# Attention softmax: fused scaling and running row minimum in the score reads, with new waits for the exponentials

A Trainium2 kernel in raw Bass, reviewed for correctness before it was run.

## The reference

~~~python
import math
import jax, jax.numpy as jnp
from jax import lax
import numpy as np
D_MODEL = 1024
BATCH = 1
SEQ = 2048
DEPTH = 1
CHUNK = 64
Q_BLOCK = 128
A_HEADS = 4
A_DH = D_MODEL // 16
B_HEADS = 8
B_DH = D_MODEL // 16
IDX_HEADS = 16
IDX_DH = 64
TOPK_MAX = 256
D_FF = 4 * D_MODEL
EPS = 1e-6
D_MIX = A_HEADS * 2 * A_DH + B_HEADS * B_DH
IN_SIZES = (A_HEADS * 2 * A_DH, A_HEADS * 2 * A_DH, A_HEADS * 2 * A_DH,
            B_HEADS * B_DH, B_DH, B_DH,
            IDX_HEADS * IDX_DH, IDX_DH, IDX_HEADS)
N_IN = sum(IN_SIZES)
kernel_name = "hybrid_diffattn_dsa_adaln_block"
def rmsnorm(x, g):
    xf = x.astype(jnp.float32)
    y = xf * lax.rsqrt(jnp.mean(xf * xf, axis=-1, keepdims=True) + EPS)
    return y.astype(x.dtype) * g
def alibi_slopes(n):
    return jnp.asarray(2.0 ** (-8.0 * np.arange(1, n + 1, dtype=np.float32) / n), dtype=jnp.float32)
def chunk_allowed(q_pos, k_pos):
    return k_pos[None, :] < (q_pos[:, None] // CHUNK + 1) * CHUNK
def split_columns(proj):
    offsets = []
    acc = 0
    for size in IN_SIZES[:-1]:
        acc += size
        offsets.append(acc)
    return jnp.split(proj, offsets, axis=-1)
def diff_attention_block(q1, q2, k1, k2, v, lam, lam_init, subln_g, q_pos, slopes):
    L = k1.shape[1]
    k_pos = jnp.arange(L, dtype=jnp.int32)
    dist = jnp.abs(q_pos[:, None] - k_pos[None, :]).astype(jnp.float32)
    bias = jnp.where(chunk_allowed(q_pos, k_pos)[None],
                     -slopes[:, None, None] * dist[None], -jnp.inf)
    scale = A_DH ** -0.5
    s1 = jnp.einsum('bqhd,bkhd->bhqk', q1, k1).astype(jnp.float32) * scale + bias
    s2 = jnp.einsum('bqhd,bkhd->bhqk', q2, k2).astype(jnp.float32) * scale + bias
    attn = jax.nn.softmax(s1, axis=-1) - lam.astype(jnp.float32) * jax.nn.softmax(s2, axis=-1)
    o = jnp.einsum('bhqk,bkhv->bqhv', attn.astype(v.dtype), v)
    o = rmsnorm(o, subln_g) * (1.0 - lam_init)
    return o.reshape(o.shape[0], o.shape[1], -1)
def dsa_block(q, k, v, q_idx, k_idx, w_idx, q_pos, slopes, topk):
    L = k.shape[1]
    k_pos = jnp.arange(L, dtype=jnp.int32)
    rel = jax.nn.relu(jnp.einsum('bqhd,bkd->bqhk', q_idx, k_idx))
    score = jnp.einsum('bqh,bqhk->bqk', w_idx, rel).astype(jnp.float32)
    score = jnp.where(chunk_allowed(q_pos, k_pos)[None], score, -jnp.inf)
    kk = min(topk, L)
    top_val, top_idx = lax.top_k(score, kk)
    valid = top_val > -jnp.inf
    k_sel = jax.vmap(lambda kb, ib: kb[ib])(k, top_idx)
    v_sel = jax.vmap(lambda vb, ib: vb[ib])(v, top_idx)
    logits = jnp.einsum('bqhd,bqkd->bhqk', q, k_sel).astype(jnp.float32) * (B_DH ** -0.5)
    dist = jnp.abs(q_pos[None, :, None] - top_idx).astype(jnp.float32)
    logits = logits - slopes[None, :, None, None] * dist[:, None]
    logits = jnp.where(valid[:, None], logits, -jnp.inf)
    p = jax.nn.softmax(logits, axis=-1)
    o = jnp.einsum('bhqk,bqkd->bqhd', p.astype(v_sel.dtype), v_sel)
    return o.reshape(o.shape[0], o.shape[1], -1)
def setup_inputs(seed: int = 0) -> dict:
    key = jax.random.key(seed)
    ks = jax.random.split(key, 16)
    nrm = jax.random.normal
    f32 = jnp.float32
    return {
        "x": nrm(ks[0], (BATCH, SEQ, D_MODEL), f32),
        "c": nrm(ks[1], (BATCH, D_MODEL), f32),
        "norm1_g": 1.0 + 0.02 * nrm(ks[2], (DEPTH, D_MODEL), f32),
        "norm2_g": 1.0 + 0.02 * nrm(ks[3], (DEPTH, D_MODEL), f32),
        "w_ada": nrm(ks[4], (DEPTH, D_MODEL, 6 * D_MODEL), f32) * D_MODEL ** -0.5,
        "b_ada": 0.02 * nrm(ks[5], (DEPTH, 6 * D_MODEL), f32),
        "w_in": nrm(ks[6], (DEPTH, D_MODEL, N_IN), f32) * D_MODEL ** -0.5,
        "lam_q1": 0.1 * nrm(ks[7], (DEPTH, A_DH), f32),
        "lam_k1": 0.1 * nrm(ks[8], (DEPTH, A_DH), f32),
        "lam_q2": 0.1 * nrm(ks[9], (DEPTH, A_DH), f32),
        "lam_k2": 0.1 * nrm(ks[10], (DEPTH, A_DH), f32),
        "subln_g": 1.0 + 0.02 * nrm(ks[11], (DEPTH, 2 * A_DH), f32),
        "w_out": nrm(ks[12], (DEPTH, D_MIX, D_MODEL), f32) * D_MIX ** -0.5,
        "w_ff1": nrm(ks[13], (DEPTH, D_MODEL, D_FF), f32) * D_MODEL ** -0.5,
        "w_ff2": nrm(ks[14], (DEPTH, D_FF, D_MODEL), f32) * D_FF ** -0.5,
        "final_g": 1.0 + 0.02 * nrm(ks[15], (D_MODEL,), f32),
    }
def reference(x, c, norm1_g, norm2_g, w_ada, b_ada, w_in, lam_q1, lam_k1, lam_q2, lam_k2,
              subln_g, w_out, w_ff1, w_ff2, final_g):
    B, S, _ = x.shape
    topk = min(TOPK_MAX, S // 4)
    slopes_a = alibi_slopes(A_HEADS)
    slopes_b = alibi_slopes(B_HEADS)
    pos = jnp.arange(S, dtype=jnp.int32)
    cond = jax.nn.silu(c)
    for l in range(DEPTH):
        lam_init = 0.8 - 0.6 * math.exp(-0.3 * l)
        mod = jnp.einsum('bd,de->be', cond, w_ada[l]) + b_ada[l]
        sh1, sc1, g1, sh2, sc2, g2 = [m[:, None, :] for m in jnp.split(mod, 6, axis=-1)]
        h = rmsnorm(x, norm1_g[l]) * (1.0 + sc1) + sh1
        proj = jnp.einsum('bsd,de->bse', h, w_in[l])
        aq, ak, av, bq, bk, bv, iq, ik, iw = split_columns(proj)
        aq = aq.reshape(B, S, A_HEADS, 2, A_DH)
        ak = ak.reshape(B, S, A_HEADS, 2, A_DH)
        av = av.reshape(B, S, A_HEADS, 2 * A_DH)
        bq = bq.reshape(B, S, B_HEADS, B_DH)
        iq = iq.reshape(B, S, IDX_HEADS, IDX_DH)
        iw = iw * (IDX_HEADS * IDX_DH) ** -0.5
        lam = (jnp.exp(jnp.sum(lam_q1[l] * lam_k1[l])) - jnp.exp(jnp.sum(lam_q2[l] * lam_k2[l]))
               + lam_init)
        blocks = []
        for i in range(S // Q_BLOCK):
            q0, q_end = i * Q_BLOCK, (i + 1) * Q_BLOCK
            q_pos = pos[q0:q_end]
            oa = diff_attention_block(aq[:, q0:q_end, :, 0], aq[:, q0:q_end, :, 1],
                                      ak[:, :q_end, :, 0], ak[:, :q_end, :, 1], av[:, :q_end],
                                      lam, lam_init, subln_g[l], q_pos, slopes_a)
            ob = dsa_block(bq[:, q0:q_end], bk[:, :q_end], bv[:, :q_end],
                           iq[:, q0:q_end], ik[:, :q_end], iw[:, q0:q_end],
                           q_pos, slopes_b, topk)
            blocks.append(jnp.concatenate([oa, ob], axis=-1))
        mix = jnp.concatenate(blocks, axis=1)
        x = x + g1 * jnp.einsum('bsm,md->bsd', mix, w_out[l])
        h2 = rmsnorm(x, norm2_g[l]) * (1.0 + sc2) + sh2
        ff = jnp.einsum('bsf,fd->bsd',
                        jnp.square(jax.nn.relu(jnp.einsum('bsd,df->bsf', h2, w_ff1[l]))), w_ff2[l])
        x = x + g2 * ff
    return rmsnorm(x, final_g)
_drawn_inputs = setup_inputs
def setup_inputs(seed=0):
    import zlib
    import numpy as np
    out = dict(_drawn_inputs(seed))
    spreads = {}
    factors = {'norm2_g': 10.555,
     'lam_q1': 37.576,
     'lam_k1': 59.432,
     'lam_q2': 33.307,
     'lam_k2': 53.107,
     'subln_g': 7.725,
     'final_g': 7.947}
    for name, (base, spread) in spreads.items():
        noise = np.random.default_rng([zlib.crc32(name.encode()), seed]).standard_normal(out[name].shape)
        drawn = base * np.exp(spread * noise) if base else spread * noise
        out[name] = __import__('jax').numpy.asarray(drawn.astype(out[name].dtype))
    for name, factor in factors.items():
        out[name] = (out[name] * factor).astype(out[name].dtype)
    return out
~~~

## The kernel before

This version passed the check below.

Parts that the change does not touch are left out, as marked.

~~~python
import math
from contextlib import ExitStack
import concourse.bass as bass
from concourse import mybir
F32 = mybir.dt.float32
F32R = mybir.dt.float32r
I32 = mybir.dt.int32
U8 = mybir.dt.uint8
I8 = mybir.dt.int8
ALU = mybir.AluOpType
ACT = mybir.ActivationFunctionType
AX = mybir.AxisListType
P = 128
SEQ = 2048
DM = 1024
KT = DM // P
FF = 4 * DM
NB = SEQ // P
GT = 512
NG = SEQ // GT
DH = 64
A_HEADS, B_HEADS, I_HEADS = 4, 8, 16
N_IN = 3280
CT = (N_IN + P - 1) // P
LAST_COLS = N_IN - (CT - 1) * P
R_AQ, R_AK, R_AV, R_BQ, R_BK, R_BV, R_IQ, R_IK, R_IW = 0, 512, 1024, 1536, 2048, 2112, 2176, 3200, 3264
TOPK = min(256, SEQ // 4)
EPS = 1e-6
LAM_INIT = 0.8 - 0.6 * math.exp(0.0)
BIG = 1e30
SLOPE_A = [2.0 ** (-8.0 * (h + 1) / A_HEADS) for h in range(A_HEADS)]
SLOPE_B = [2.0 ** (-8.0 * (h + 1) / B_HEADS) for h in range(B_HEADS)]
IW_SCALE = (I_HEADS * DH) ** -0.5
TOPK_ROUNDS = 24
SHIFT_EXP = -12.0 * math.log(2.0)
SCH = 1024
QU = 3
TR = 3
PT = 3
INDEX_LATENCY, INDEX_SLACK = 0.15, 0.12
REST_FROM, REST_PACE, REST_LOAD, ROUNDS = 102.09, 1.0, 9.0, 0.2
INDEX_PLACES = dict(evac=50.6, evac_lo=49.92, relu=-1.01, mm=-1.08, index=-1.64, add=0.48, chain0=0.58, lo=-0.51, chain1=0.76,
                    keep=-1.78, split=-1.67)
ATT_LATENCY, ATT_SLACK = 0.15, 0.07
SCORES_AHEAD = 0.32
PLACES = dict(read=-0.51, exp=1.08, pv=0.17, backed=-3.5, score=-0.1, combine=0.22, bias=0.65, turn=-0.05, turned=0.81,
              back=1.09, out=-0.5, search=0.19, keep=-3.36)
SEARCHES, ROUND = {12: 81.4, 13: 70.4, 14: 65.5, 15: 77.7}, 0.42
INDEX_TILES = [17, 18, 19, CT - 1, 20, 21, 22, 23, 24]
assert sorted(INDEX_TILES) == list(range(R_IQ // P, CT))
SPLIT = 12
def bc(ap, n=P):
    return ap.partition_broadcast(n)
class Scratch:
    def __init__(self, nc):
        def t(name, shape):
            return nc.dram_tensor("dram_" + name, shape, F32, kind="Internal").ap()
# ... lines 58 to 61 left out
        self.masks = nc.dram_tensor("dram_masks", [NB, P, SEQ], U8, kind="Internal").ap()
# ... lines 63 to 67 left out
class Keep:
    def __init__(self, nc, ctx):
        def sb(name, shape, dt=F32):
            return ctx.enter_context(nc.sbuf_tensor(name, shape, dt))
# ... lines 72 to 84 left out
def index_projection(nc, keep, scr, x, w_in, ht_hi, ht_lo, xt_first, ada_first, lamt, w_early, rest, c, norm1_g, norm2_g, w_ada, b_ada,
                     lam_q1, lam_k1, lam_q2, lam_k2):
    EC = 6 * DM // GT
    FIRST_CHUNKS = (2, 3, 0, 1)
    CHUNKS = FIRST_CHUNKS + tuple(range(4, EC))
    KH = KT // 2
    B_SH1, B_SC1, B_G1, B_SH2, B_SC2, B_G2 = range(0, 6 * KT, KT)
    VEC, TURNED = 64, 256
# ... lines 93 to 95 left out
    TG = GT // P
    EV = 2
    WS = 3
    PB = 3
    EARLY = 3
    ADA_FROM = EARLY * NG - 2
    NI = len(INDEX_TILES)
# ... lines 103 to 105 left out
    with ExitStack() as ctx:
        def sb(name, shape, dt=F32):
            return ctx.enter_context(nc.sbuf_tensor(name, shape, dt))
        def sem(name):
            return ctx.enter_context(nc.semaphore(name))
# ... lines 111 to 133 left out
        tps = ctx.enter_context(nc.psum_tensor("tps", [P, 4, GT], F32))
        ps = ctx.enter_context(nc.psum_tensor("ps", [P, PB, GT], F32))
        cps = ctx.enter_context(nc.psum_tensor("col_psum", [P, GT], F32))
# ... lines 137 to 191 left out
        with nc.Block(no_gpsimd_drain=True) as block:
# ... lines 193 to 256 left out
            def _(act):
# ... lines 258 to 275 left out
                def squares(g, tiles):
# ... lines 277 to 279 left out
                    for t in tiles:
                        if g or t:
                            act.wait_ge(s_ss, g * TG + t)
                        nc.scalar.activation(junk(g), xt(g)[:, t, :], ACT.Square,
                                             accum_out=ss[:, g * TG + t:g * TG + t + 1]).then_inc(s_ss, 1)
                def root(g):
                    act.wait_ge(s_var, g + 1)
                    cols = slice(g * TG, (g + 1) * TG)
                    nc.scalar.activation(rstd[:, cols], rstd[:, cols], ACT.Sqrt).then_inc(s_std, 1)
                def first_parts(g, ks):
                    for k in ks:
                        n = g * KT + k
                        if k % 2:
# ... lines 293 to 296 left out
                            nc.scalar.activation(u[:, 1, :], tps[:, k % 4, :], ACT.Identity, bias=keep.cols[:, 1, k:k + 1],
                                                 scale=keep.cols[:, 0, k:k + 1]).then_inc(s_uo, 1)
                        act.wait_ge(s_uo if k % 2 else s_ue, n // 2 + 1)
                        nc.scalar.activation(ht_hi[:, g, k, :], u[:, k % 2, :], ACT.Copy).then_inc(s_hh, 1)
                act.wait_ge(s_c, 16)
                nc.scalar.activation(ecol[:], ccol[:], ACT.Exp, scale=-1.0).then_inc(s_exp, 1)
                act.wait_ge(s_lam, 2)
                nc.scalar.activation(lams[:, 2:4], lams[:, 0:2], ACT.Exp).then_inc(s_exp, 1)
                squares(0, range(TG))
                split_w(0)
                root(0)
                act.wait_ge(s_rstd, 1)
                for t in range(TG):
                    nc.scalar.activation(xt(0)[:, t, :], xt(0)[:, t, :], ACT.Copy, scale=rstd[:, t:t + 1]).then_inc(s_xn, 1)
                split_w(1)
                split_w(2)
# ... lines 313 to 339 left out
            def _(dve):
# ... lines 341 to 385 left out
                nc.vector.memset(gcol[:], 0.0).then_inc(s_ones, 1)
                nc.vector.memset(scale[0:DH], 1.0).then_inc(s_sc, 1)
                nc.vector.memset(scale[DH:P], IW_SCALE).then_inc(s_sc, 1)
                dve.wait_ge(s_exp, 1)
                then(nc.vector.tensor_scalar(ecol[:], ecol[:], 1.0, None, ALU.add))
                then(nc.vector.reciprocal(ecol[:], ecol[:]))
                then(nc.vector.tensor_tensor(cond[:], ccol[:], ecol[:], ALU.mult))
                def lambdas():
                    dve.wait_ge(s_lin, 64)
                    for n in range(2):
                        nc.vector.tensor_tensor_reduce(out=lamj[:], in0=lamt[:, 2 * n, :], in1=lamt[:, 2 * n + 1, :],
                                                       scale=1.0, scalar=0.0, op0=ALU.mult, op1=ALU.add,
                                                       accum_out=lams[:, n:n + 1]).then_inc(s_lam, 1)
                        dve.wait_ge(s_lam, n + 1)
                def variance(g):
# ... lines 401 to 534 left out
REST_TILES = list(range(INDEX_TILES[0]))
FULL_TILES = range(R_AV // P, R_AV // P + 4)
IQU = 2
FIRST_LOADS, FIRST_WEIGHTS = 10.0, 6.0
# ... lines 539 to 663 left out
def indexing(nc, keep, scr, w_in, ht_hi, ht_lo, rest, before):
# ... lines 665 to 673 left out
    with ExitStack() as ctx:
        def sb(name, shape, dt=F32):
            return ctx.enter_context(nc.sbuf_tensor(name, shape, dt))
        def sem(name):
            return ctx.enter_context(nc.semaphore(name))
# ... lines 679 to 692 left out
        sps = ctx.enter_context(nc.psum_tensor("isps", [P, 2, SCH], F32))
        ps = ctx.enter_context(nc.psum_tensor("r_ps", [P, 4, GT], F32))
# ... lines 695 to 716 left out
        TK_NT, TK_N, TK_G, TK_R, TK_LO, TK_HI, TK_NEED, TK_T = range(8)
        iw_rows = [ranks[n][0:I_HEADS, 0:SEQ - 2 * P] for n in (1, 2)]
        with nc.Block(no_gpsimd_drain=True) as block:
# ... lines 720 to 828 left out
            def _(act):
                before.wait(act)
                for job in plan:
# ... lines 832 to 837 left out
                    elif job.kind == "count" and job.on_act:
# ... lines 839 to 842 left out
                        nc.scalar.activation(below[:, q, 0:length].bitcast(I8), ranks[job.k % 3][:, 0:length], ACT.Sign,
                                             bias=tk[:, q, TK_NT:TK_NT + 1],
                                             accum_out=tk[:, q, TK_N:TK_N + 1]).then_inc(s_cnt[q], 1)
                    elif job.kind == "split":
                        act.wait_ge(s_w, 16 * job.n)
# ... lines 848 to 863 left out
            def _(dve):
# ... lines 865 to 869 left out
                before.wait(dve)
                nc.vector.memset(scale[:], 1.0).then_inc(s_sc, 1)
                dve.wait_ge(s_sc, 1)
                for h in range(A_HEADS):
# ... lines 874 to 888 left out
                for job in plan:
# ... lines 890 to 894 left out
                    if job.kind == "add":
# ... lines 896 to 905 left out
                        else:
                            dve.wait_ge(s_acc, job.n - job.chunks + 1)
                            nc.vector.scalar_tensor_tensor(out=dst, in0=got, scalar=w, in1=dst,
                                                           op0=ALU.mult, op1=ALU.add).then_inc(s_acc, 1)
# ... lines 910 to 927 left out
                    elif job.kind == "count" and not job.on_act:
                        dve.wait_ge(s_thr[q], job.marks)
                        nc.vector.tensor_scalar(below[:, q, 0:length], row, col(TK_T), None,
                                                ALU.is_ge, ALU.add, accum_out=col(TK_N)).then_inc(s_cnt[q], 1)
                    elif job.kind == "judge":
                        counts[q] += 1
# ... lines 934 to 971 left out
def values(nc, keep, scr, late, block, va, vb):
    TG = GT // P
    with ExitStack() as ctx:
        def sb(name, shape, dt=F32):
            return ctx.enter_context(nc.sbuf_tensor(name, shape, dt))
        def sem(name):
            return late.enter_context(nc.semaphore(name))
# ... lines 979 to 983 left out
        ps = ctx.enter_context(nc.psum_tensor("v_psum", [P, 4, GT], F32))
        ps2 = ctx.enter_context(nc.psum_tensor("w_psum", [P, 4, GT], F32))
# ... lines 986 to 1029 left out
SETS = FF // 2 // P
WOPS = 8
RING = 4
def output_mlp(nc, keep, scr, late, block, done, x, subln_g, w_out, w_ff1, w_ff2, final_g, out):
    FIRST, LAST = -2, NB + 1
    LOOP, LOOP_END = 4, NB - 8
    HALF = SEQ // 2
    HF = FF // 2
    D2 = DM // 2
    KH = KT // 2
    NS = 2 * SETS
    PER = NS // 2
    PAIRS = HF // (2 * P)
    STAGES = (P_A11, P_S1, P_S2, P_A12, P_S3, P_S4, P_A22)
    NT = HALF // P
    B_X, B_Z, B_Y, B_W = range(4)
# ... lines 1046 to 1058 left out
    LOWS = ((P_A11, P_S2, P_S1, P_S3, P_A12, P_S4, P_A22), (P_S1, P_A11, P_S2, P_S3, P_A12, P_S4, P_A22))
    SUMS = {P_S1: 1, P_S3: 2, P_S2: 3, P_S4: 4}
    ON_ACT = (0, 1, PER - 2, PER - 1, PER, PER + 1)
    w1_view = w_ff1[0].rearrange("(k p) f -> p k f", p=P)
    with ExitStack() as ctx:
        def sb(name, shape, dt=F32):
            return ctx.enter_context(nc.sbuf_tensor(name, shape, dt))
        def sem(name):
            return late.enter_context(nc.semaphore(name))
        with ExitStack() as one:
            def sb1(name, shape, dt=F32):
                return one.enter_context(nc.sbuf_tensor(name, shape, dt))
# ... lines 1071 to 1078 left out
        with ExitStack() as two:
            def sb2(name, shape, dt=F32):
                return two.enter_context(nc.sbuf_tensor(name, shape, dt))
# ... lines 1082 to 1094 left out
        with ExitStack() as zero:
            def sb0(name, shape, dt=F32):
                return zero.enter_context(nc.sbuf_tensor(name, shape, dt))
# ... lines 1098 to 1116 left out
        with ExitStack() as copied:
            copied.enter_context(nc.sbuf_tensor("before_s4", [P, 4 * DM + DM + 4 * DM + 8 * DM + 20 * DM], F32))
            s2_copy = copied.enter_context(nc.sbuf_tensor("s2_copy", [P, 4, KH, P], F32))
        with ExitStack() as banks:
            ps = banks.enter_context(nc.psum_tensor("m_ps", [P, 8, GT], F32))
        mps = ctx.enter_context(nc.psum_tensor("mps", [P, DM], F32))
        ops = ctx.enter_context(nc.psum_tensor("ops", [P, 2, DM], F32))
        hps = ctx.enter_context(nc.psum_tensor("hps", [P, DM], F32))
# ... lines 1125 to 1403 left out
        def _(act):
            act.wait_ge(s_gc, 1)
            def step(t, slot):
# ... lines 1407 to 1415 left out
                if there(t - 1):
                    act.wait_ge(s_x1, t)
                    nc.scalar.activation(ojunk[:], x1[:, other], ACT.Square, accum_out=oss[:, 0:1]).then_inc(s_ss, 1)
                    act.wait_ge(s_var, t)
                    nc.scalar.activation(oss[:, 2:3], oss[:, 1:2], ACT.Sqrt).then_inc(s_std, 1)
                if there(t + 2):
# ... lines 1422 to 1426 left out
                    act.wait_ge(s_q, t + 3)
                    nc.scalar.activation(st[:, 6:8, :], st[:, 4:6, :], ACT.Sqrt).then_inc(s_r, 1)
            def h_hi(half, j):
                if half:
# ... lines 1431 to 1569 left out
            def square(m):
# ... lines 1571 to 1574 left out
                nc.scalar.activation(junk[:, m % 2], total[:, 2 * group:2 * group + 2, t, :], ACT.Square,
                                     accum_out=ss[:, 0, m:m + 1]).then_inc(c_ss, 1)
            def root(k, a, b):
                act.wait_ge(c_var, k)
# ... lines 1579 to 1605 left out
        def _(dve):
# ... lines 1607 to 1624 left out
            def step(t, slot):
# ... lines 1626 to 1664 left out
                if there(t + 2):
# ... lines 1666 to 1668 left out
                    then(nc.vector.tensor_scalar(st[:, 0, :], st[:, 0, :], 1e-15, None, ALU.max))
                    nc.vector.reciprocal(st[:, 1, :], st[:, 0, :]).then_inc(s_hs, 1)
                if there(t - 1):
                    dve.wait_ge(s_std, t)
# ... lines 1673 to 1753 left out
            def squared(n, op, at):
                dve.wait_ge(c_c, 5 * n + at)
                v = act_in[:, op]
                if n in ON_ACT:
                    if op != 7:
                        return
                    dve.wait_ge(c_a, 8 * n + 3)
                nc.vector.scalar_tensor_tensor(out=v, in0=v, scalar=0.0, in1=v, op0=ALU.max, op1=ALU.mult).then_inc(c_a, 1)
            def stored(n, op):
                if n:
# ... lines 1764 to 1869 left out
            for n in range(NS):
# ... lines 1871 to 1887 left out
                if n not in ON_ACT:
                    dve.wait_ge(c_re, n + 1)
                    nc.vector.scalar_tensor_tensor(out=act_in[:, P_A11], in0=bank(n, 0), scalar=0.0,
                                                   in1=act_in[:, P_A11], op0=ALU.max, op1=ALU.mult).then_inc(c_a, 1)
                w1_low(n + 1, 0)
                part2(n)
# ... lines 1894 to 1984 left out
            def variance(k, a, b):
                dve.wait_ge(c_ss, b)
                nc.vector.tensor_scalar(ss[:, 1, a:b], ss[:, 0, a:b], 1.0 / DM, EPS, ALU.mult, ALU.add).then_inc(c_var, 1)
            def scale(k, a, b):
                dve.wait_ge(c_std, k)
                nc.vector.reciprocal(ss[:, 3, a:b], ss[:, 2, a:b]).then_inc(c_rs, 1)
# ... lines 1991 to 2143 left out
class Job:
    def __init__(self, kind, engine, cost, key, group=None, after=(), score=None, **fields):
        self.kind, self.engine, self.cost, self.key, self.group = kind, engine, cost, key, group
        self.after, self.score, self.end = list(after), score, None
# ... lines 2148 to 2371 left out
def attention(nc, keep, scr, late, block, va, vb, s_va, s_vb, spent):
# ... lines 2373 to 2375 left out
    for job in plan:
        if job.kind == "score" and job.n_unit > seen:
# ... lines 2378 to 2380 left out
            units.append([row + head * DH, job.block, 0])
        if job.kind == "score":
            units[job.n_unit][2] = job.n + 1
    with ExitStack() as ctx:
        def sb(name, shape, dt=F32):
            return ctx.enter_context(nc.sbuf_tensor(name, shape, dt))
        def sem(name):
            return late.enter_context(nc.semaphore(name))
# ... lines 2389 to 2396 left out
        chosen = sb("chosen", [P, SEQ], U8)
        bias = sb("bias", [P, 2, SEQ])
        probs = sb("probs", [P, 4, SEQ])
        pt = sb("pt", [P, PT, GT])
# ... lines 2401 to 2404 left out
        tk = sb("tk2", [P, 8])
        stat = sb("stat", [P, 8, 4])
        rinv = sb("rinv", [P, 8])
        fac = sb("fac", [P, 2])
        sps = ctx.enter_context(nc.psum_tensor("sps", [P, 2, SCH], F32))
        tps = ctx.enter_context(nc.psum_tensor("tps2", [P, TR, GT], F32))
        ops = ctx.enter_context(nc.psum_tensor("ops2", [P, 2 * P], F32))
        s_k = [sem(f"s_k_in{n}") for n in range(NG)]
        s_q = [sem(f"s_q_in{n}") for n in range(QU)]
        s_qk = sem("s_scores")
        s_sf = sem("s_scores_read")
        s_negm = sem("s_maxima")
        s_exp = sem("s_exps")
        s_comb = sem("s_combined")
# ... lines 2419 to 2435 left out
        TK_NT, TK_N, TK_G, TK_R, TK_LO, TK_HI, TK_NEED, TK_T = range(8)
        @block.sync
        def _(sp):
            def load_unit(n):
# ... lines 2440 to 2443 left out
                for half in range(2):
                    sp.dma_start(queries[half * DH:(half + 1) * DH, n % QU].rearrange("p m r q -> p (m r) q").bitcast(F32),
                                 view).then_inc(s_q[n % QU], 16)
            places = [(ka[:, hm], R_AK + hm * DH) for hm in range(2 * A_HEADS)]
            places += [(kb, R_BK)]
            def load_keys(dst, row, g):
# ... lines 2450 to 2469 left out
        def _(pool):
# ... lines 2471 to 2476 left out
            biased, kept, outs, asked = 1, SPLIT - 1, 0, SPLIT
            for job in plan:
                g = job.group
                if job.kind == "fetch":
# ... lines 2481 to 2484 left out
                elif job.kind == "keep":
# ... lines 2486 to 2488 left out
                    kept = job.block
                elif job.kind == "bias":
                    biased = job.block
                elif job.kind == "backed" or job.kind == "out" and not g.sparse:
                    if g.sparse:
                        pool.wait_ge(s_te, g.back + 1)
                        col, width = 512 + (g.g - 2) * 2 * DH, 2 * DH
                    else:
                        pool.wait_ge(s_oe, g.n + 1)
                        col, width = g.g * 2 * P, 2 * P
                    pool.dma_start(scr.mix[g.block * P:(g.block + 1) * P, col:col + width],
                                   mixst[:, 0:width]).then_inc(s_mst, 16)
                    outs += 1
                if asked < NB and kept >= asked and biased >= asked - 1:
# ... lines 2503 to 2510 left out
        def _(pe):
# ... lines 2512 to 2515 left out
            groups = 0
            for job in plan:
                if job.kind == "score":
                    unit = job.n_unit
                    if unit > seen:
                        seen = unit
                        pe.wait_ge(s_q[unit % QU], 32 * (unit // QU + 1))
                    if job.n >= 2:
                        before = by_number[job.n - 2]
                        pe.wait_ge(s_sf, before.read)
                    keys = kb if job.what == "sparse" else ka[:, 2 * job.head + (job.what == "map2"), :]
                    for a in range(0, job.width, GT):
                        b = min(a + GT, job.width)
                        if (job.c * SCH + a) // GT == groups:
                            pe.wait_ge(s_k[groups], 16 * (2 * A_HEADS + 1))
                            groups += 1
                        for n in range(2):
                            mm = nc.tensor.matmul(sps[:, job.n % 2, a:b], queries[:, unit % QU, job.m, n, :],
                                                  keys[:, job.c * SCH + a:job.c * SCH + b],
                                                  start=n == 0, stop=n == 1)
                    mm.then_inc(s_qk, 1)
                elif job.kind == "turn":
                    g = job.group
                    if job.first == 0:
                        if g.sparse:
                            pe.wait_ge(s_exp, g.last_exp)
                        else:
# ... lines 2543 to 2552 left out
                elif job.kind == "pv":
# ... lines 2554 to 2557 left out
                    for kk in range(job.tiles):
                        kt = job.first + kk
                        slot, at = (job.slot + kk // 2) % PT, kk % 2
                        if g.sparse:
                            half = kt % 2 * DH
                            mm = nc.tensor.matmul(ops[half:half + DH, 0:2 * P], vb[:, kt, :],
                                                  pt[:, slot, at * 2 * P:(at + 1) * 2 * P],
                                                  start=kt < 2, stop=kt >= g.tiles - 2)
                        else:
                            for hh in range(2):
                                head = 2 * g.g + hh
                                mm = nc.tensor.matmul(ops[:, hh * P:(hh + 1) * P],
                                                      pt[:, slot, (2 * at + hh) * P:(2 * at + hh + 1) * P],
                                                      va[:, kt, head * P:(head + 1) * P],
                                                      start=kt == 0 and hh == 0, stop=kt == g.tiles - 1,
                                                      skip_group_check=True)
                    mm.then_inc(s_pv, 1)
                elif job.kind == "back":
                    g = job.group
                    pe.wait_ge(s_oe, g.n + 1)
                    if job.turn >= TR:
                        pe.wait_ge(s_te, job.turn - TR + 1)
                    rows = DH if g.tiles == 1 else P
                    for hh in range(2):
                        tr = nc.tensor.matmul(tps[:, job.turn % TR, hh * DH:(hh + 1) * DH],
                                              ot[0:rows, hh * P:(hh + 1) * P], stack[0:rows, :],
                                              start=True, stop=True)
                    tr.then_inc(s_t, 1)
        @block.scalar
        def _(act):
            for half in range(2):
                rows = slice(half * DH, (half + 1) * DH)
                nc.scalar.activation(stack[rows, :], keep.ident[rows, rows], ACT.Copy).then_inc(s_id, 1)
            for job in plan:
                if job.kind == "exp":
                    act.wait_ge(s_negm, job.hm + 1)
                    row = second[:, 0:job.length] if job.what == "map2" else probs[:, job.n_head % 4, 0:job.length]
                    slope = (SLOPE_B if job.what == "sparse" else SLOPE_A)[job.head]
                    nc.scalar.activation(row, row, ACT.Exp, bias=stat[:, job.hm % 8, 2:3], scale=slope,
                                         accum_out=stat[:, job.hm % 8, 3:4]).then_inc(s_exp, 1)
                elif job.kind == "count" and job.on_act:
                    act.wait_ge(s_thr, job.marks)
                    nc.scalar.activation(tie[:, 0:job.length].bitcast(I8), rank[:, 0:job.length], ACT.Sign,
                                         bias=tk[:, TK_NT:TK_NT + 1],
                                         accum_out=tk[:, TK_N:TK_N + 1]).then_inc(s_cnt, 1)
                elif job.kind == "turned":
                    act.wait_ge(s_t, job.of.turn + 1)
                    if job.reader:
                        act.wait_ge(s_pv, job.reader.pv + 1)
                    width = job.tiles * 2 * P
                    nc.scalar.activation(pt[:, job.slot % PT, 0:width], tps[:, job.of.turn % TR, 0:width],
                                         ACT.Copy).then_inc(s_te, 1)
                elif job.kind == "out":
                    g = job.group
                    act.wait_ge(s_pv, g.last_pv)
                    if g.sparse:
                        rows = DH if g.tiles == 1 else P
                        nc.scalar.activation(ot[0:rows], ops[0:rows, 0:2 * P], ACT.Copy).then_inc(s_oe, 1)
                    else:
                        act.wait_ge(s_rinv, g.last_rinv)
                        if g.n:
                            act.wait_ge(s_mst, 16 * g.n)
                        for hh in range(2):
                            o = nc.scalar.activation(mixst[:, hh * P:(hh + 1) * P],
                                                     ops[:, hh * P:(hh + 1) * P], ACT.Copy,
                                                     scale=rinv[:, g.heads[hh] % 8:g.heads[hh] % 8 + 1])
                        o.then_inc(s_oe, 1)
                elif job.kind == "backed":
# ... lines 2626 to 2629 left out
                    for hh in range(2):
                        o = nc.scalar.activation(mixst[:, hh * DH:(hh + 1) * DH],
                                                 tps[:, job.of.turn % TR, hh * DH:(hh + 1) * DH], ACT.Copy,
                                                 scale=rinv[:, g.heads[hh] % 8:g.heads[hh] % 8 + 1])
                    o.then_inc(s_te, 1)
        @block.vector
        def _(dve):
# ... lines 2637 to 2645 left out
            then(nc.vector.tensor_copy(probs[:, 1, 0:P], probs[:, 0, 0:P].bitcast(I32)))
            then(nc.vector.tensor_tensor(table[:, SEQ - P:SEQ], table[:, SEQ - P:SEQ], probs[:, 1, 0:P], ALU.min))
            then(nc.vector.memset(table[0:DH, SEQ - DH:SEQ], -BIG))
            def col(n):
                return tk[:, n:n + 1]
            combined = counted = 0
            for job in plan:
                if job.kind == "start":
                    n = job.length
                    row = rank[:, 0:n]
                    dve.wait_ge(s_rank, 16 * (job.block - SPLIT + 1))
                    then(nc.vector.tensor_reduce(col(TK_R), row, AX.X, ALU.max, apply_absolute_value=True))
                    then(nc.vector.tensor_scalar(col(TK_R).bitcast(I32), col(TK_R).bitcast(I32), 0x7F800000, None,
                                                 ALU.bitwise_and))
                    then(nc.vector.tensor_scalar(col(TK_R), col(TK_R), 2.0, 2.0 ** -100, ALU.mult, ALU.max))
                    nc.vector.memset(col(TK_NT), 0.0)
                    then(nc.vector.memset(rank[0:DH, n - DH:n], -BIG))
                    then(nc.vector.tensor_scalar(steps[:, 0:1], col(TK_R), -1.0, None, ALU.mult))
                    at = 1
                    while at < TOPK_ROUNDS:
                        more = min(at, TOPK_ROUNDS - at)
                        ins = nc.vector.tensor_scalar(steps[:, at:at + more], steps[:, 0:more], 2.0 ** -at, None,
                                                      ALU.mult)
# ... lines 2669 to 2672 left out
                elif job.kind == "count" and not job.on_act:
                    dve.wait_ge(s_thr, job.marks)
                    nc.vector.tensor_scalar(tie[:, 0:job.length], rank[:, 0:job.length], col(TK_T), None,
                                            ALU.is_ge, ALU.add, accum_out=col(TK_N)).then_inc(s_cnt, 1)
                elif job.kind == "judge":
                    counted += 1
# ... lines 2679 to 2688 left out
                elif job.kind == "mask":
# ... lines 2690 to 2699 left out
                    then(nc.vector.tensor_scalar(under, row, col(TK_HI), None, ALU.is_le, ALU.add,
                                                 accum_out=col(TK_N)))
                    nc.vector.tensor_scalar(col(TK_NEED), col(TK_N), float(TOPK - n), None, ALU.add)
                    then(nc.vector.scalar_tensor_tensor(out=tied, in0=row, scalar=col(TK_LO), in1=under,
                                                        op0=ALU.is_ge, op1=ALU.mult))
                    then(nc.vector.tensor_tensor_scan(out=row, data0=tied, data1=tied, initial=0.0,
                                                      op0=ALU.add, op1=ALU.max))
                    then(nc.vector.scalar_tensor_tensor(out=tied, in0=row, scalar=col(TK_NEED), in1=tied,
                                                        op0=ALU.is_le, op1=ALU.mult))
                    nc.vector.tensor_tensor(under, under, tied, ALU.subtract).then_inc(s_mask, 1)
                elif job.kind == "bias":
                    b, n = job.block, job.length
                    if b < SPLIT:
                        dve.wait_ge(s_ch, 16 * (b - 1))
                    else:
                        dve.wait_ge(s_cl, 16 * (b - SPLIT + 1))
                    nc.vector.scalar_tensor_tensor(out=bias[:, b % 2, 0:n], in0=chosen[:, 0:n], scalar=-BIG,
                                                   in1=table[:, SEQ - n:SEQ], op0=ALU.mult,
                                                   op1=ALU.min).then_inc(s_bias, 1)
                elif job.kind == "read":
                    dve.wait_ge(s_qk, job.score.n + 1)
                    row = second if job.what == "map2" else probs[:, job.n_head % 4, :]
                    if job.c == 0:
                        if job.what == "map2":
                            if combined:
                                dve.wait_ge(s_comb, combined)
                        elif job.n_head >= 4:
                            dve.wait_ge(s_t, freed[job.n_head - 4])
                    if job.what == "sparse" and job.block >= 2:
                        dve.wait_ge(s_bias, job.block - 1)
                        add = bias[:, job.block % 2, job.c * SCH:job.c * SCH + job.width]
                    else:
                        a = SEQ - P * (job.block + 1) + job.c * SCH
                        add = table[:, a:a + job.width]
                    st = stat[:, job.hm % 8, :]
                    slope = (SLOPE_B if job.what == "sparse" else SLOPE_A)[job.head]
                    nc.vector.tensor_tensor_reduce(out=row[:, job.c * SCH:job.c * SCH + job.width],
                                                   in0=sps[:, job.score.n % 2, 0:job.width], in1=add, scale=1.0,
                                                   scalar=-3e38, op0=ALU.add, op1=ALU.max,
                                                   accum_out=st[:, job.c:job.c + 1]).then_inc(s_sf, 1)
                    if job.last:
                        dve.wait_ge(s_sf, job.read)
                        if job.chunks == 2:
                            then(nc.vector.tensor_tensor(st[:, 0:1], st[:, 0:1], st[:, 1:2], ALU.max))
                        shift = SHIFT_EXP if job.what == "map1" else 0.0
                        nc.vector.tensor_scalar(st[:, 2:3], st[:, 0:1], -slope, shift, ALU.mult,
                                                ALU.add).then_inc(s_negm, 1)
                elif job.kind == "combine":
                    dve.wait_ge(s_exp, job.hm + 2)
                    a, b, r = job.hm % 8, (job.hm + 1) % 8, job.head % 8
                    then(nc.vector.reciprocal(fac[:, 0:1], stat[:, b, 3:4]))
                    then(nc.vector.tensor_scalar(fac[:, 1:2], stat[:, a, 3:4], fac[:, 0:1], keep.neg_lam[:],
                                                 ALU.mult, ALU.mult))
                    nc.vector.reciprocal(rinv[:, r:r + 1], stat[:, a, 3:4]).then_inc(s_rinv, 1)
                    n = job.length
                    nc.vector.scalar_tensor_tensor(out=probs[:, job.head % 4, 0:n], in0=second[:, 0:n],
                                                   scalar=fac[:, 1:2], in1=probs[:, job.head % 4, 0:n],
                                                   op0=ALU.mult, op1=ALU.add).then_inc(s_comb, 1)
                    combined = job.n
                elif job.kind == "sums":
                    dve.wait_ge(s_exp, job.hm + 2)
                    a, r = job.hm % 8, job.head % 8
                    nc.vector.reciprocal(rinv[:, r:r + 2], stat[:, a:a + 2, 3]).then_inc(s_rinv, 1)
        dense = [job for job in plan if job.group and not job.group.sparse]
        stores = [job.group.block for job in plan
                  if job.kind == "backed" or job.kind == "out" and not job.group.sparse]
        return Done(s_qk, 1 + max(job.n for job in dense if job.kind == "score"),
                    s_pv, max(job.group.last_pv for job in dense if job.kind == "pv"),
                    s_mask, NB - SPLIT, s_bias, NB - 2,
                    s_mst, 16 * (1 + max(n for n, b in enumerate(stores) if b < 2)), 16 * len(stores))
class Done:
    def __init__(self, s_qk, keys_read, s_pv, values_read, s_mask, masks, s_bias, biases, s_mst, first_mix, mix):
        self.s_qk, self.keys_read = s_qk, keys_read
        self.s_pv, self.values_read = s_pv, values_read
# ... lines 2774 to 2776 left out
def hybrid_block(nc, x, c, norm1_g, norm2_g, w_ada, b_ada, w_in, lam_q1, lam_k1, lam_q2, lam_k2,
                 subln_g, w_out, w_ff1, w_ff2, final_g, out):
    scr = Scratch(nc)
    with ExitStack() as ctx:
        keep = Keep(nc, ctx)
        first = nc.free_semaphores[0]
        with ExitStack() as over:
            over.enter_context(nc.sbuf_tensor("first_high_group", [P, KT, GT], F32))
            w_early = over.enter_context(nc.sbuf_tensor("w_early", [P, 2, KT, P], F32))
            over.enter_context(nc.sbuf_tensor("before_last_group", [P, 2 * KT * GT - 2 * KT * P - 4 * DH], F32))
            lamt = over.enter_context(nc.sbuf_tensor("lamt", [P, 4, DH], F32))
            xt_first = over.enter_context(nc.sbuf_tensor("xt_first", [P, GT // P, DM], F32))
            over.enter_context(nc.sbuf_tensor("first_low_group", [P, KT, GT], F32))
            ada_first = over.enter_context(nc.sbuf_tensor("ada_first", [P, 3, KT, GT], F32))
        with ExitStack() as inner:
            ht_hi = inner.enter_context(nc.sbuf_tensor("ht_hi", [P, NG, KT, GT], F32R))
            ht_lo = inner.enter_context(nc.sbuf_tensor("ht_lo", [P, NG, KT, GT], F32R))
            with ExitStack() as over:
                rest = Rest(over.enter_context(nc.sbuf_tensor("r_w_raw", [P, KT, P], F32)),
                            over.enter_context(nc.sbuf_tensor("r_w_hi", [P, 2, KT, P], F32R)),
                            over.enter_context(nc.sbuf_tensor("r_w_lo", [P, 2, KT, P], F32R)))
# ... lines 2798 to 2801 left out
        with ExitStack() as late, nc.Block(no_gpsimd_drain=True) as block:
            with ExitStack() as inner:
                va = inner.enter_context(nc.sbuf_tensor("va", [P, NB, 512], F32))
                vb = inner.enter_context(nc.sbuf_tensor("vb", [P, NB, DH], F32))
# ... lines 2806 to 2808 left out
_INS = ["x", "c", "norm1_g", "norm2_g", "w_ada", "b_ada", "w_in", "lam_q1", "lam_k1", "lam_q2", "lam_k2",
        "subln_g", "w_out", "w_ff1", "w_ff2", "final_g"]
def kernel(**inputs):
# ... lines 2812 to 2816 left out
    for name in _INS:
        a = np.ascontiguousarray(inputs[name])
        arrays[f"in_{name}"] = a
        args.append(nc.dram_tensor(f"in_{name}", a.shape, mybir.dt.from_np(a.dtype), kind="ExternalInput").ap())
    args.append(nc.dram_tensor("out_0", (1, SEQ, DM), F32, kind="ExternalOutput").ap())
# ... lines 2822 to 2825 left out
~~~

## The change

The change takes small vector instructions out of the softmax path. The read of each score chunk now multiplies by `-slope` and keeps a running minimum, so the last chunk's accumulator is already the bias that the exponential needs. Exponentials of the second map and of the sparse heads can then start from the read itself. Only the first map still needs an extra instruction, for its constant shift.

~~~diff
--- before.py
+++ after.py
@@ -2587,14 +2587,18 @@
         def _(act):
             for half in range(2):
                 rows = slice(half * DH, (half + 1) * DH)
                 nc.scalar.activation(stack[rows, :], keep.ident[rows, rows], ACT.Copy).then_inc(s_id, 1)
+            negs = 0
             for job in plan:
                 if job.kind == "exp":
-                    act.wait_ge(s_negm, job.hm + 1)
+                    if job.what == "map1":
+                        negs += 1
+                        act.wait_ge(s_negm, negs)
+                    else:
+                        act.wait_ge(s_sf, max(x.read for x in plan if x.kind == "read" and x.hm == job.hm))
                     row = second[:, 0:job.length] if job.what == "map2" else probs[:, job.n_head % 4, 0:job.length]
-                    slope = (SLOPE_B if job.what == "sparse" else SLOPE_A)[job.head]
-                    nc.scalar.activation(row, row, ACT.Exp, bias=stat[:, job.hm % 8, 2:3], scale=slope,
+                    nc.scalar.activation(row, row, ACT.Exp, bias=stat[:, job.hm % 8, 2:3], scale=-1.0,
                                          accum_out=stat[:, job.hm % 8, 3:4]).then_inc(s_exp, 1)
                 elif job.kind == "count" and job.on_act:
                     act.wait_ge(s_thr, job.marks)
                     nc.scalar.activation(tie[:, 0:job.length].bitcast(I8), rank[:, 0:job.length], ACT.Sign,
@@ -2732,19 +2736,17 @@
                         a = SEQ - P * (job.block + 1) + job.c * SCH
                         add = table[:, a:a + job.width]
                     st = stat[:, job.hm % 8, :]
                     slope = (SLOPE_B if job.what == "sparse" else SLOPE_A)[job.head]
+                    if job.c:
+                        dve.wait_ge(s_sf, job.read - 1)
                     nc.vector.tensor_tensor_reduce(out=row[:, job.c * SCH:job.c * SCH + job.width],
-                                                   in0=sps[:, job.score.n % 2, 0:job.width], in1=add, scale=1.0,
-                                                   scalar=-3e38, op0=ALU.add, op1=ALU.max,
-                                                   accum_out=st[:, job.c:job.c + 1]).then_inc(s_sf, 1)
-                    if job.last:
+                                                   in0=sps[:, job.score.n % 2, 0:job.width], in1=add, scale=-slope,
+                                                   scalar=st[:, 0:1] if job.c else 3e38, op0=ALU.add, op1=ALU.min,
+                                                   accum_out=st[:, (2 if job.last else 0):(3 if job.last else 1)]).then_inc(s_sf, 1)
+                    if job.last and job.what == "map1":
                         dve.wait_ge(s_sf, job.read)
-                        if job.chunks == 2:
-                            then(nc.vector.tensor_tensor(st[:, 0:1], st[:, 0:1], st[:, 1:2], ALU.max))
-                        shift = SHIFT_EXP if job.what == "map1" else 0.0
-                        nc.vector.tensor_scalar(st[:, 2:3], st[:, 0:1], -slope, shift, ALU.mult,
-                                                ALU.add).then_inc(s_negm, 1)
+                        nc.vector.tensor_scalar(st[:, 2:3], st[:, 2:3], 1.0, SHIFT_EXP, ALU.mult, ALU.add).then_inc(s_negm, 1)
                 elif job.kind == "combine":
                     dve.wait_ge(s_exp, job.hm + 2)
                     a, b, r = job.hm % 8, (job.hm + 1) % 8, job.head % 8
                     then(nc.vector.reciprocal(fac[:, 0:1], stat[:, b, 3:4]))
~~~

## The check

The check is the build for the chip, then a run in the instruction-level simulator with its race detector on. The run must end, and the outputs must be finite and agree with the reference within bounds. The ways it can end:

A. it passes
B. a data race: two accesses to the same memory (SBUF, PSUM or DRAM) that nothing orders, a PSUM bank conflict among them
C. a semaphore race: a wait that different increments can meet, or an increment or clear that is not ordered with a wait and can change what the wait sees
D. deadlock or hang: instructions wait on each other for ever, whether the build finds the cycle, the simulator stops, or the run times out
E. NaN or inf turns up in an output or on the way
F. wrong values: finite, but they differ from the reference by more than the check allows
G. a read of memory that was never written or still holds another tile's data, or an access out of bounds
H. the build refuses the kernel: no space, an operand or instruction that the hardware rules do not allow, or a check of the builder such as low-precision accumulation
I. the chip stops the program with an error

## The review, before the run

**Numerics.** Before, the exponential saw `slope*row - slope*max`. Now `row` holds `-slope*(score+add)`, the accumulator holds its minimum, and ACT computes `exp(-1.0*row + min)`, which is the same expression. Every slope is a power of two (2^-2 to 2^-8 and 2^-1 to 2^-8), so the scaling is exact. Masked entries of about -1e30 become positive, at least 3.9e27. They stay below the 3e38 seed, cannot win the minimum, and exponentiate to 0. The first map still gets `SHIFT_EXP`, now in place on `st[:, 2:3]`. This rests on the instruction scaling before it reduces and using `scalar` as the start value. The existing calls (`scalar=-3e38` with max, `scalar=0.0` with add) fit a start value. All of them use `scale=1.0`, so they do not show where the scale applies.

**Columns of `stat`.** Lengths reach 2048 and `SCH` is 1024, so there are at most two chunks.
- One chunk: c=0 is last and writes column 2.
- Two chunks: c=0 writes column 0; c=1 reads column 0 as its start value and writes column 2.

No column is read unwritten. `dve.wait_ge(s_sf, job.read - 1)` covers the read of column 0, because chunk 0's read number is at most `job.read - 1`. The accumulator write is covered by `s_sf`; the old code relied on that too.

**Counts.** `s_negm` now rises once per first-map row, and `negs` counts first-map exponentials. The old `s_negm >= hm + 1` and `s_exp >= hm + 2` required both streams to run in `hm` order, so their first-map subsequences match. For the other rows ACT waits for the largest `read` of that `hm`, a DVE instruction earlier in the plan. DVE's self-waits name only increments already issued. These waits name earlier instructions, so no cycle appears, and `s_sf` has one incrementing engine, so no mixed increment appears. None of the visible waits outside this pair uses `s_negm`.

**Reuse of a `stat` slot after eight rows.** Column 2 is now written by the read instead of a later `tensor_scalar`. The waits that protect it, `s_t` through `freed[job.n_head - 4]` and `s_comb`, stand before the chunk-0 read. Four heads back always reaches the exponential of `hm - 8`, since a head owns at most two rows. Column 3 is read by `combine` or `sums` before the later DVE read that now releases ACT, so it keeps its order.

**`probs` and `second`.** ACT exponentiates in place only after all chunks' reads have completed. `combine` still waits for `s_exp`, which now carries the `s_sf` order. A second-map read still waits for `s_comb`. PE still waits for `before.read` before it reuses an `sps` buffer, so PSUM traffic is unchanged.

**Lost self-wait.** Sparse and second-map rows no longer execute `dve.wait_ge(s_sf, job.read)`. The buffer that might have relied on it is `bias[:, b % 2]`: the sparse reads of block b-2 read it on DVE and the `bias` job of block b overwrites it on DVE. A score two places later waits for the earlier read's `s_sf`, and DVE then waits for that score's `s_qk`. Two intervening reads therefore restore the order, as does any first-map last read, second chunk, or `sums` wait of the read's own or a later group. Block b-1's own reads should lie between, because block b's bias is normally needed only after them. A bias job placed directly after the last b-2 read would be exposed if the detector wants a wait for a same-engine write after read. The scheduler is not shown, so this is closed by likelihood only.

**Build.** `scalar=st[:, 0:1]` is a one-column fp32 operand in the same partitions. The Trainium skill page on VectorE allows [P, 1] scalar operands. Only one input comes from PSUM. What remains is whether this builder takes an AP for that argument, and `min` as the reduction. ACT's `scale=-1.0` is already used elsewhere.

The place that deserves the least trust is the new `tensor_tensor_reduce` call with its pointer start value and negative scale, followed by the `bias` slot order.

A 75%, B 9%, C 1%, D 2%, E 2%, F 4%, G 1%, H 5%, I 1%.

Forecast: A

## The result

The version failed with a data race.

~~~text
RaceCondition: Single-core race (core 0)
WRITE(bias) without proper synchronization with prior op READ(bias) which is DVE instruction #1622, but this WRITE is only synchronized with DVE instructions through #1618.
Prior Instruction I-20050 : DVE TENSOR_TENSOR_REDUCE_ADD_MIN wait:S[s_biased]>=1 out=[dt.float32@probs_set+6144:[[8192, 128], [1, 384]], dt.float32@stat_set+30:[[32, 128], [1, 1]]] in=[dt.float32@sps_set+1024:[[2048, 128], [1, 384]], dt.float32@bias_set:[[4096, 128], [1, 384]], 300000000000000000000000000000000000000, -0.00390625] isa_opcode=174 verify=True op_name=TENSOR_TENSOR_REDUCE_ADD_MIN rd1_en=True subdim=0 shape=CustomDveShape.TTSS imm2=0.0 row=2 perf_max=0 stateful=False 
Current Instruction I-20052 : DVE TensorScalarPtr wait:S[s_chosen_in]>=48 out=[dt.float32@bias_set:[[4096, 128], [1, 640]]] in=[dt.uint8@chosen_set:[[2048, 128], [1, 640]], -1000000000000000000000000000000, dt.float32@table_set+1408:[[2048, 128], [1, 640]]] op0=AluOpType.mult reverse0=False op1=AluOpType.min reverse1=False apply_transpose=False is_tensor_scalar_addr=False is_scalar_tensor_tensor=True is_tensor_tensor_scan=False negate_second_output=False  update:S[s_biased]++1
~~~

## The repair

A later version passed the same check. Against the failing version:

~~~diff
--- before.py
+++ after.py
@@ -2711,18 +2711,19 @@
                     then(nc.vector.scalar_tensor_tensor(out=tied, in0=row, scalar=col(TK_NEED), in1=tied,
                                                         op0=ALU.is_le, op1=ALU.mult))
                     nc.vector.tensor_tensor(under, under, tied, ALU.subtract).then_inc(s_mask, 1)
                 elif job.kind == "bias":
                     b, n = job.block, job.length
                     if b < SPLIT:
                         dve.wait_ge(s_ch, 16 * (b - 1))
                     else:
                         dve.wait_ge(s_cl, 16 * (b - SPLIT + 1))
+                    dve.wait_ge(s_sf, job.after[0].read)
                     nc.vector.scalar_tensor_tensor(out=bias[:, b % 2, 0:n], in0=chosen[:, 0:n], scalar=-BIG,
                                                    in1=table[:, SEQ - n:SEQ], op0=ALU.mult,
                                                    op1=ALU.min).then_inc(s_bias, 1)
                 elif job.kind == "read":
                     dve.wait_ge(s_qk, job.score.n + 1)
                     row = second if job.what == "map2" else probs[:, job.n_head % 4, :]
                     if job.c == 0:
                         if job.what == "map2":
                             if combined:
~~~

## Why

**What the two instructions are.** The write takes `S[s_chosen_in]>=48` and covers 640 columns of `bias_set` from offset 0. With `dve.wait_ge(s_ch, 16 * (b - 1))` and `bias[:, b % 2, 0:n]`, that is the "bias" job of block 4, in slot 0.

The read covers 384 columns of the same slot and waits `S[s_biased]>=1`, which is `dve.wait_ge(s_bias, job.block - 1)` for block 2. It uses `-0.00390625`, that is -2^-8, the negated slope of sparse head 7. So it is block 2's read for its last sparse head. Its accumulator goes to `stat_set+30` = 7 × 4 + 2, the column written when `job.last` holds.

**How the order was lost.** The "bias" branch never waited for the readers of its slot. It waits only for the mask load (`s_ch` or `s_cl`). Before the change the order came as a by-product. Every row's last read was followed by `dve.wait_ge(s_sf, job.read)`, because the old code went on to build column 2 from the accumulator. After that wait DVE had seen the read complete, so any later DVE write of the slot was ordered.

The change puts that wait under `if job.last and job.what == "map1":`. A sparse row has no wait after its last read. For block 2, with 384 columns and one chunk, `if job.c:` adds none before it either. Order could return through a later read two scores on (`s_sf` to PE, then `s_qk`), a first-map last read, or a "sums" or "combine" wait on `s_exp`. None of these had covered the read when block 4's bias was issued. The tool says so: the read is DVE instruction #1622, and the write is ordered only through #1618.

**The repair.** It is one line, `dve.wait_ge(s_sf, job.after[0].read)`, in front of the bias write. `s_sf` is incremented by the reading instruction itself, and among the printed lines only by DVE reads. The wait therefore makes the missing edge from read to write explicit. It supplies an actual ordering and does not hide the access from the checker.

For this to hold for every block from 4 on, where a slot is reused, `job.after[0]` must be the last reader of the slot, or a later read. The construction of `after` is not printed. That reading is inferred from the constructor's `after` field and from the repaired version passing.

**What the repair leaves as it was.** The negative scale, the `min` reduction with its running start value, column 2 as the direct bias, `scale=-1.0` on ACT, `negs` and the new `s_sf` wait on ACT all survive the repair untouched. So does `if job.c: dve.wait_ge(s_sf, job.read - 1)`.

**Not settled.** The plan is not shown. The ids I-20050 and I-20052 suggest that the bias job came almost directly after the read, but how ids are given out is not shown either. Whether later blocks would also have been reported was not run, as the tool names one pair. Whether the output values would have been wrong is not shown.

## On a chip

Nothing shown settles it. The Trainium skill's page "VectorE: DVE Perf Modes" reports stale data for a same-engine read after a write with no semaphore, but it measures no write after a read, which is the case here. Both instructions sit in order on one strictly first-in-first-out engine, so the checker's objection is certain and harm on silicon is only possible.

## The review in hindsight

The review found the exact hazard: the lost `dve.wait_ge(s_sf, job.read)`, the buffer `bias[:, b % 2]`, and the pair of block b-2's reads and block b's bias job. It gave B 9% and forecast A.

The step that went wrong is "Block b-1's own reads should lie between, because block b's bias is normally needed only after them." That takes the latest moment the bias is needed for the earliest moment it may be written. With two slots, block b's bias may be built as soon as block b-2's last read is done, and building it while block b-1 uses the other slot is what the second slot allows.

The printed code could have shown that nothing in it forces the order, though not where the scheduler puts the job. The "bias" branch waits only for `s_ch` or `s_cl`. On the Pool side the condition `kept >= asked and biased >= asked - 1` names no read of block b-1; `asked` starts at `SPLIT`, so the condition says nothing of block 4, whose mask load is not printed. No printed line forces a read of block b-1 between the two, so the suspicion was, in the review's own words, "closed by likelihood only".

The new `tensor_tensor_reduce` call, with its pointer start value and negative scale, was put first in distrust, ahead of the `bias` slot order. The tool's own line prints the form with the constant start value as `TENSOR_TENSOR_REDUCE_ADD_MIN`, and the repaired version, which keeps the call unchanged, passed the check.

## What to carry to other kernels

When a change removes a wait together with the small instruction it served, list every buffer read or written by the waited-for instruction or by any other instruction that the wait covered, such as earlier ones on the same engine, and find for each the wait or explicit drain that now orders its next user. Instructions on one engine count too: the race detector reported a DVE write after a DVE read. For a buffer with two slots, test the earliest point at which the next write may be issued, and put an explicit wait on the slot's last reader in front of that write.
